# A change to a kernel

A Trainium2 kernel in raw Bass. Each change is traced through the code before it is run; then its result is given, and at the end why.

## The inputs

From the reference program:

~~~python
D_MODEL = 1024
BATCH = 1
SEQ = 256
DEPTH = 1
HEAD_DIM = 64
N_ATTN_HEADS = (D_MODEL // 2) // HEAD_DIM
ATTN_WIDTH = N_ATTN_HEADS * HEAD_DIM
MOBA_BLOCK = 256
MOBA_TOPK = 3
Q_CHUNK = 128
SGU_WIDTH = D_MODEL // 2
N_SGU_GROUPS = 8
SGU_GROUP_DIM = SGU_WIDTH // N_SGU_GROUPS
SGU_CHUNK = 128
D_FF = 4 * D_MODEL
N_MOD = 6
IN_WIDTH = 3 * ATTN_WIDTH + 2 * SGU_WIDTH + 2 * D_MODEL
EPS = 1e-6
_first_inputs = first_inputs
_narrow_inputs = first_inputs
DEPTH_2 = 2
GRID_W = 64
CTX_LEN = 256
MLA_HEADS = 8
Q_LORA = 256
KV_LORA = 128
QK_NOPE = 64
QK_ROPE = 32
V_HEAD = 64
QK_HEAD = QK_NOPE + QK_ROPE
ROPE_BASE = 10000.0
Q_BLOCK = 128
FNET_GROUPS = 4
FNET_GROUP_DIM = 64
FNET_C = FNET_GROUPS * FNET_GROUP_DIM
CONV_C = 256
CONV_W = 31
N_BRANCH = 3
PEER_HEADS = 8
N_KEYS = 128
N_EXPERTS = N_KEYS * N_KEYS
D_KEY = 128
PEER_TOPK = 16
PEER_CHUNK = 128
KV_IN = KV_LORA + QK_ROPE
REST_SPLITS = [Q_LORA, Q_LORA + FNET_C, Q_LORA + FNET_C + 2 * CONV_C]
def setup_inputs(seed=0):
    out = dict(first_inputs(seed))
    for name, value in second_inputs(seed + 1).items():
        if name != "x":
            out[name + "_2"] = value
    return out
def setup_inputs(seed=0):
    import zlib
    import numpy as np
    out = dict(_drawn_inputs(seed))
    spreads = {}
    factors = {'ctx_2': 8.0,
     'c_ctx_2': 8.0,
     'b_mod_2': 8.0,
     'g_norm1_2': 8.0,
     'g_ckv_2': 8.0,
     'w_ukv_2': 4.322,
     'g_cq_2': 8.0,
     'w_uq_2': 8.0,
     'g_qn_2': 8.0,
     'g_kn_2': 8.0,
     'b_dw_2': 8.0,
     'g_cln_2': 8.0,
     'b_cln_2': 8.0,
     'wb_attn_2': 4.219,
     'g_norm2_2': 8.0,
     'w_query_2': 3.843,
     'sub_keys_2': 3.848,
     'u_tab_2': 4.317,
     'v_tab_2': 3.868}
    for name, (base, spread) in spreads.items():
        noise = np.random.default_rng([zlib.crc32(name.encode()), seed]).standard_normal(out[name].shape)
        drawn = base * np.exp(spread * noise) if base else spread * noise
        out[name] = jnp.asarray(drawn.astype(out[name].dtype))
    for name, factor in factors.items():
        out[name] = (out[name] * factor).astype(out[name].dtype)
    return out
~~~

## The kernel

This version passes the check below. Parts that the changes do not touch are left out, as marked.

~~~python
import concourse.bass as bass
from concourse import mybir
from contextlib import ExitStack
P = 128
D = 1024
DT = D // P
SEQ = 256
TALL = 2 * SEQ
EPS = 1e-6
LAYERS = 2
HEADS1, HD1 = 8, 64
SGU_W, SGU_G = 512, 8
FF_Q = 4
MH, QK, NOPE, ROPE, VH = 8, 96, 64, 32, 64
KV_IN, Q_LORA, FN_C, CV_C, CV_W = 160, 256, 256, 256, 31
PAD = CV_W // 2
COL_ZF = KV_IN + Q_LORA
COL_ZC = COL_ZF + FN_C
COL_ZG = COL_ZC + 2 * CV_C
PH, NKEY, TOPK = 8, 128, 16
# ... lines 21 to 26 stand in the diff
STEPS = ["residue", "parts", "top 0", "top 1", "top 2", "top 3", "pairs 0", "pairs 1", "pairs 2", "pairs 3",
         "keys 0", "keys 1", "keys 2", "keys 3", "experts"]
VEC = {}
_at = 0
# ... lines 31 to 46 left out
def two_blocks_kernel(nc, A, out):
# ... lines 48 to 50 left out
    AX = mybir.AxisListType
    MUL, ADD, SUB = ALU.mult, ALU.add, ALU.subtract
    ctx = ExitStack()
    with ctx:
        def sb(name, shape, dt=f32):
            return ctx.enter_context(nc.sbuf_tensor(name, shape, dt))
        sems = {}
        def sem(name):
            if name not in sems:
                sems[name] = ctx.enter_context(nc.semaphore(name))
            return sems[name]
        X = sb("X", [P, DT, TALL])
        H = sb("H", [P, DT, SEQ])
        RING = 3
        W = sb("W", [P, RING, 4096])
# ... lines 66 to 72 stand in the diff
        gel = sb("gel", [P, SLOTS])
        idxT = sb("idxT", [P, 2, P], u32)
        gateT = sb("gateT", [P, 2, P])
        vec = sb("vec", [P, NVEC])
        ident = sb("ident", [P, P])
        ones = sb("ones", [P, P])
        tri = sb("tri", [P, P])
        dftc = sb("dftc", [P, 2, P])
        ropet = sb("ropet", [QK, 2, SEQ])
# ... lines 82 to 91 stand in the diff
        gs = sb("gs", [P, 2, DT])
        half = sb("half", [P, DT])
        lnh = sb("lnh", [P, 4])
        stat = sb("stat", [P, 4, 16])
        iotax = sb("iotax", [P, TOPK, TOPK], bf16)
        qroot = sb("qroot", [P, 16])
        qneg = sb("qneg", [P, 16])
        varb = sb("varb", [P, 512])
# ... lines 100 to 105 stand in the diff
                n *= s
            words = n if dt is None else (n + 1) // 2
            assert at + words <= ARENA
            ap = arena[0:parts, at:at + words]
# ... lines 110 to 121 left out
        MODBUF = 4
        def mod_chunk(i):
            j = i % MODBUF
            place = W[:, RING - 1, :] if j == MODBUF - 1 else UV[:, 4 * j:4 * j + 4, :].rearrange("p a b -> p (a b)")
            return place.rearrange("p (k n) -> p k n", n=512)
# ... lines 127 to 174 left out
        hres = view(4096, D)
        eqp = view(4096, PH, TOPK, TOPK, dt=bf16)
        hp3 = view(5120, D, dt=bf16)
# ... lines 178 to 193 left out
        hp1 = view(8720, D, dt=bf16)
        hp2 = view(9232, D, dt=bf16)
        NBANK, HB, YB = 8, 0, 4
        ps = ctx.enter_context(nc.psum_tensor("ps", [P, NBANK, 512], f32))
# ... lines 198 to 217 left out
        def mixer_chunks(tag):
# ... lines 219 to 230 left out
            for j in range(2):
                for b, (wb, kt) in enumerate([("wb_attn_2", 4), ("wb_fnet_2", 2), ("wb_conv_2", 2)]):
                    at = COL_ZG + b * D + j * 512
# ... lines 234 to 242 left out
        for j in range(2):
            for b, w in enumerate(("w_proj_attn", "w_proj_sgu")):
# ... lines 245 to 249 left out
        for what, q in FFN:
            for j in range(2):
                if what == "a":
                    chunk(("ffa", q, j), cols(rows(A["w_ff1"][0]), 2 * q + j), 8, 512)
                else:
                    chunk(("ffb", q, j), cols(rows(A["w_ff2"][0][q * D:(q + 1) * D, :]), j), 8, 512)
        mixer_chunks("x0")
        mixer_chunks("c1")
        mixer_chunks("x1")
        chunk_at = {c[0]: i for i, c in enumerate(chunks)}
# ... lines 260 to 268 left out
        SEGMENTS = [(0, 4 * PAIRS), (4 * PAIRS, 6 * PAIRS)]
        def in_h(n):
            return slice(n % 2 * P, n % 2 * P + P)
        def x_at(g):
            tok = 2 * g
            return tok if g < 4 * PAIRS else tok - 2 * SEQ + SEQ
# ... lines 275 to 277 left out
        def _(pe):
            mm = pe.matmul
# ... lines 280 to 283 left out
            def claim(name, b):
# ... lines 285 to 288 left out
                return ps[:, b, :]
            def bank(name):
                b = pool.pop(0)
                pool.append(b)
                return claim(name, b)
# ... lines 294 to 297 left out
            def full(last, name):
                group[name][0] = fulls[0]
                fulls[0] += 1
                last.then_inc(sem("psum_full"), 1)
# ... lines 302 to 307 left out
            def acc_mm(o, lhs, rhs):
                n = len(lhs)
                for k in range(n):
                    last = mm(o, lhs[k], rhs[k], start=(k == 0), stop=(k == n - 1))
                return last
            def feature(o, w, col, src, kt, m=P, first=False, c=slice(0, SEQ)):
                for k in range(kt):
                    if first:
                        pe.wait_ge(sem("h_ready"), h_base[0] + k + 1)
                    last = mm(o, w[:, k, col:col + m], src[:, k, c], start=(k == 0), stop=(k == kt - 1))
                return last
            def duo(name, w, at, src, kt, first=False):
                o = bank(name)
                for e in range(2):
                    last = feature(o[:, e * SEQ:(e + 1) * SEQ], w, at[e], src, kt, first=first and e == 0)
# ... lines 323 to 339 stand in the diff
                if r == 0 and f:
                    pe.wait_ge(sem("y_copied"), f)
                for tok in (2 * g, 2 * g + 1):
                    pe.wait_ge(sem(f"v_arrived{tok % SLOTS}"), 16 * (tok // SLOTS + 1))
                for tok in (2 * g, 2 * g + 1):
                    for hf in range(2):
                        q = GROUP * (2 * (tok % 2) + hf)
                        last = mm(ps[q:q + GROUP, YB, :], acts[:, tok % SLOTS, GROUP - 1 - r:2 * GROUP - 1 - r],
                                  Vs[:, tok % SLOTS, hf * 512:(hf + 1) * 512], start=(r == 0), stop=(r == GROUP - 1))
                last.then_inc(sem("outputs"), 1)
            def turn_back(f):
                pe.wait_ge(sem("y_copied"), f + 1)
                o = bank(("yt", f))
                for c in range(4):
                    last = pe.transpose(o[:, c * P:(c + 1) * P], yfill[:, c * P:(c + 1) * P], ident[:, :])
                full(last, ("yt", f))
            def visit(g):
                g0 = segment[0]
                spread(g)
                if g - 2 >= g0:
                    outputs(g - 2)
                if g - 3 >= g0 and (g - 3) % GROUP == GROUP - 1:
                    turn_back((g - 3) // GROUP)
            segment = [0, 0]
            def beat(key, us):
# ... lines 365 to 368 left out
                while owed[0] >= PACE and seen[0] < min(segment[1], PAIRS * ready[0]):
# ... lines 370 to 387 left out
            def close_stream(s):
# ... lines 389 to 392 left out
                turn_back(g1 // GROUP - 1)
                streaming[0] = False
                pe.wait_ge(sem("dots"), 2 * g1)
                pool.extend(range(YB + 1))
            pending = []
            def turn_rows():
                u = pending.pop(0)
                pe.wait_ge(sem("rows_copied"), u + 1)
                o = bank(("mt", u))
                for c in range(4):
                    last = pe.transpose(o[:, c * P:(c + 1) * P], yfill[:, c * P:(c + 1) * P], ident[:, :])
                full(last, ("mt", u))
            def modulation(u, flush=False):
                o = bank(("mr", u))
# ... lines 407 to 412 left out
                for kk in range(4):
                    for j in range(2):
                        for kh in range(2):
                            q = 32 * (2 * j + kh)
                            last = mm(o[q:q + 32, :], cond32[:, 4 * kh + kk, :], w[j][:, 4 * kh + kk, :], start=(kk == 0), stop=(kk == 3))
                full(last, ("mr", u))
# ... lines 419 to 492 left out
            def mixer_front(tag):
# ... lines 494 to 555 left out
                def key_sums(i):
                    pe.wait_ge(sem("head_squares"), nxt("head_squares"))
                    for e in range(2):
                        k = 2 * i + e
                        last = mm(sums[0:8, 0:SEQ], onecol[0:QK, 7 - k:15 - k], hsq[:, i % 2, e * SEQ:(e + 1) * SEQ], start=(k == 0), stop=(k == 7))
# ... lines 561 to 564 left out
                for i in range(5):
                    if i < 4:
                        o = bank((tag, "hp", i))
                        for e in range(2):
                            h = 2 * i + e
                            last = mm(o[0:NOPE, e * SEQ:(e + 1) * SEQ], wkv[:, 0, h * P:h * P + NOPE], ckv[:, :], start=True, stop=True)
                        full(last, (tag, "hp", i))
# ... lines 572 to 576 left out
                full(last, (tag, "hsum"))
                give_back((tag, "hsum"))
                mods_at(tag, "heads")
                if whole:
# ... lines 581 to 583 left out
                    for i in range(4, 9):
                        if i < 8:
                            o = bank((tag, "hp", i))
                            for e in range(2):
                                last = feature(o[0:QK, e * SEQ:(e + 1) * SEQ], wuq, (2 * i + e - 8) * QK, cq, 2, m=QK)
                            full(last, (tag, "hp", i))
                            if i == 7:
                                done_with_weights()
                        if i > 4:
                            pe.wait_ge(sem("head_squares"), nxt("head_squares"))
                            for e in range(2):
                                for t in range(2):
                                    k = 2 * (2 * (i - 5) + e) + t
                                    at = e * SEQ + t * P
                                    last = mm(sums[:, k:k + 1], hsq[:, (i - 1) % 2, at:at + P], onecol[0:QK, 7:8], start=True, stop=True)
# ... lines 599 to 601 left out
                    full(last, (tag, "qsum"))
# ... lines 603 to 605 left out
                for i in range(4):
                    o = bank((tag, "hb", i))
                    for e in range(2):
                        last = mm(o[0:QK, e * SEQ:(e + 1) * SEQ], ident[0:8, 2 * i + e:2 * i + e + 1].to_broadcast([8, QK]), hrs[:, :], start=True, stop=True)
                    full(last, (tag, "hb", i))
                    if tag[0] == "x":
                        o = bank((tag, "hr", i))
                        full(mm(o[0:QK, :], rotm[:, :], wide(qT[:, 2 * i:2 * i + 2, :]), start=True, stop=True), (tag, "hr", i))
# ... lines 614 to 617 left out
            def conv_sums(tag, name, signal, src):
                pe.wait_ge(sem(signal), nxt(signal))
                o = bank((tag, name))
                full(acc_mm(o[:, 0:SEQ], [ones[:, :]] * 2, [src[:, c, :] for c in range(2)]), (tag, name))
# ... lines 622 to 637 left out
            def hidden(n, claimed):
                for a in range(2):
                    o = claimed(("ht", n, a))
                    for k in range(4):
# ... lines 642 to 647 stand in the diff
                for e in range(4):
                    last = feature(o[:, e * P:(e + 1) * P], w, e * P, H, DT, first=first and e == 0, c=in_h(n))
                full(last, ("wq", n, u))
                if n % 2:
                    done_with_weights()
            def scores(n, a):
                pe.wait_ge(sem("query_ready"), 4 * (n // 2) + 2 * (n % 2) + a + 1)
                for p in range(2):
                    o = bank(("sc", n, a, p))
                    for hh in range(4):
                        h = 4 * a + hh
                        last = mm(o[:, hh * P:(hh + 1) * P], qp[64 * p:64 * p + 64, h, in_h(n)],
                                  keys[64 * p:64 * p + 64, h, :], start=True, stop=True)
                    full(last, ("sc", n, a, p))
                beat(("sc", n, a), 2.0)
            def routes(n, beside={}):
# ... lines 664 to 670 left out
                o = bank(("ij", n))
                pe.transpose(o[:, 0:P], eid, ident[:, :])
                full(pe.transpose(o[:, P:2 * P], gat.rearrange("p a b -> p (a b)"), ident[:, :]), ("ij", n))
                ready[0] = n + 1
                ready_at[n] = seen[0]
            def route_first(tag):
# ... lines 677 to 683 left out
                for u in range(2):
                    query(tag, n + 1, u)
                    beat(("wq", n + 1, u), 7.0)
                hidden(n, hold)
# ... lines 688 to 702 stand in the diff
                    duo(("in1", j, d), w, [(2 * d + e) * P for e in range(2)], H, DT, first=(j + d == 0))
                    beat(("in1", j, d), 7.0)
                done_with_weights()
            BESIDE = {"top 0": [lambda: norm("f", "n1")], "top 2": [lambda: first_products(0)], "pairs 2": [lambda: first_products(1)]}
            def first_block():
                for j in range(2, 5):
# ... lines 709 to 712 left out
                    for t in range(2):
                        o = bank(("in1", j, t))
                        full(acc_mm(o, [H[:, k, t * P:(t + 1) * P] for k in range(DT)], [w[:, k, :] for k in range(DT)]), ("in1", j, t))
                        beat(("in1", j, t), 7.0)
                    done_with_weights()
                def scores1(h, t):
                    r = slice((h % 2) * HD1, (h % 2) * HD1 + HD1)
# ... lines 720 to 723 left out
                for p in range(4):
                    o = bank(("sg", p))
                    for c in range(2):
                        last = mm(o[:, c * SEQ:(c + 1) * SEQ], vs1[:, c, p * P:(p + 1) * P], wide(wsg1[:, 2 * p:2 * p + 2, :]), start=True, stop=True)
                    full(last, ("sg", p))
# ... lines 729 to 753 left out
            stream("tile 0 done", max(seen[0], PAIRS + 2))
            route_first("x0")
            stream("tile 1 done", max(seen[0], 2 * PAIRS + 2))
            route_second("x0")
            stream("context done", max(seen[0], 2 * PAIRS + 4))
            mixer_front("c1")
# ... lines 760 to 765 left out
        def full_bank(eng, name):
            g, b = group[name]
            eng.wait_ge(sem("psum_full"), g + 1)
            return ps[:, b, :]
# ... lines 770 to 772 left out
        def _(sp):
            sp.dma_start(vec[:, :], A["vec"]).then_inc(sem("vec_loaded"), 16)
            sp.dma_start(ident[:, :], A["ident"]).then_inc(sem("ident_set"), 16)
            sp.dma_start(X[:, :, 0:SEQ], A["ctxT"]).then_inc(sem("ctx_loaded"), 16)
# ... lines 777 to 791 left out
            for i in range(2, len(chunks)):
                weight(i)
                what = chunks[i][0]
                if what == ("dft", "c0"):
                    sp.dma_start(X[:, :, SEQ:], A["xT"]).then_inc(sem("x_loaded"), 16)
                if what == ("in1", 3):
# ... lines 798 to 800 left out
                    for p in range(4):
                        for a in range(2):
                            sp.dma_start(bsg1[64 * a:64 * a + 64, p, :], A["b_sgu"][0, 2 * p + a:2 * p + a + 1, :].to_broadcast([64, P])).then_inc(sem("bsg_loaded"), 16)
# ... lines 804 to 807 left out
            sp.dma_start(out, X[:, :, SEQ:]).then_inc(sem("stored"), 16)
            sp.wait_ge(sem("stored"), 16)
        @block.vector
        def _(dve):
            nxt = counter()
            chain = [0]
            def link(ins):
                chain[0] += 1
                ins.then_inc(sem("dve_chain"), 1)
                dve.wait_ge(sem("dve_chain"), chain[0])
            def mean_square(name, v, n, p):
                link(dve.tensor_scalar(out=v, in0=p, scalar1=1.0 / n, scalar2=EPS, op0=MUL, op1=ADD))
            def rsqrt(v, r, tmp):
# ... lines 821 to 824 left out
                link(dve.scalar_tensor_tensor(out=r, in0=tmp, scalar=1.5, in1=r, op0=ADD, op1=MUL))
            segment, done = [0], []
            def dot(g):
# ... lines 828 to 834 stand in the diff
                n, t, j = 2 * g // P, 2 * g % P, 2 * g % SLOTS
                dve.wait_ge(sem("gelus"), g + 1)
                if g >= SLOTS // 2:
                    dve.wait_ge(sem("outputs"), g - SLOTS // 2 + 1)
                dve.tensor_tensor(out=acts[:, j:j + 2, GROUP - 1], in0=gel[:, j:j + 2], in1=gateT[:, n % 2, t:t + 2],
                                  op=MUL).then_inc(sem("acts"), 1)
            def add_outputs(f):
                at, l = x_at(f * GROUP), int(f >= 8)
                p = full_bank(dve, ("yt", f)).rearrange("p (c s h r) -> p c s h r", c=4, s=2, h=2)
                for k in range(DT):
                    x = X[:, k, at:at + FILL].rearrange("p (r s) -> p s r", s=2)
                    last = dve.scalar_tensor_tensor(out=x, in0=p[:, k % 4, :, k // 4, :],
                                                    scalar=mod2[:, l, 40 + k, at // SEQ:at // SEQ + 1], in1=x, op0=MUL, op1=ADD)
# ... lines 848 to 850 left out
            def visit(g):
# ... lines 852 to 855 left out
                if g - 3 >= segment[0] and (g - 3) % GROUP == GROUP - 1:
                    add_outputs((g - 3) // GROUP)
# ... lines 858 to 860 left out
            def close_stream(s):
# ... lines 862 to 864 left out
                add_outputs(g1 // GROUP - 1)
            pending = []
            def add_rows():
# ... lines 868 to 870 left out
                f = slice(8 * m, 8 * m + 8)
                if which == "ada":
                    dst = mod1[:, f].rearrange("p (j c) -> p j c", c=4)
                    link(dve.tensor_tensor(out=dst, in0=p[:, 0, :, :, 0], in1=V("b_ada")[:, f].rearrange("p (j c) -> p j c", c=4), op=ADD))
                    link(dve.tensor_tensor(out=dst, in0=p[:, 1, :, :, 0], in1=dst, op=ADD))
                else:
                    bias = V("b_mod", l)[:, f].rearrange("p (j c) -> p j c", c=4)
                    for s in range(2):
                        dst = mod2[:, l, f, s].rearrange("p (j c) -> p j c", c=4)
                        link(dve.tensor_tensor(out=dst, in0=p[:, 0, :, :, 1 + s], in1=bias, op=ADD))
                        link(dve.tensor_tensor(out=dst, in0=p[:, 1, :, :, 1 + s], in1=dst, op=ADD))
# ... lines 882 to 888 left out
            def mods_at(tag, place):
                if tag == "c0":
                    for u in MODS_AT.get(place, ()):
# ... lines 892 to 896 left out
            def prepare(tag, which):
# ... lines 898 to 902 left out
                link(dve.scalar_tensor_tensor(out=gs[:, i, :], in0=gates(tag, 4 if i else 1), scalar=1.0, in1=g, op0=ADD, op1=MUL))
                dve.sem_inc(sem("mod_ready"), 1)
            def norm(tag, which):
                c = COLS[tag]
                p = full_bank(dve, (tag, which))
                mean_square((tag, which), varb[:, 0:SEQ], D, p[:, 0:SEQ])
# ... lines 909 to 912 left out
                if which != "n3":
                    r = rstd[:, 0:SEQ].unsqueeze(1).to_broadcast([P, 2, SEQ])
                    for u in range(4):
                        dve.tensor_tensor(out=H[:, 2 * u:2 * u + 2, :], in0=X[:, 2 * u:2 * u + 2, c], in1=r, op=MUL).then_inc(sem("xn_ready"), 1)
# ... lines 917 to 986 left out
            def mixer_front(tag):
# ... lines 988 to 1087 left out
                def rotate(i):
# ... lines 1089 to 1091 left out
                    dve.tensor_tensor(out=p, in0=p, in1=ropet[NOPE:QK, 1, :].unsqueeze(1).to_broadcast(two), op=MUL)
                    link(dve.tensor_tensor(out=dst, in0=dst, in1=ropet[NOPE:QK, 0, :].unsqueeze(1).to_broadcast(two), op=MUL))
                    link(dve.tensor_tensor(out=dst, in0=dst, in1=p, op=ADD))
# ... lines 1095 to 1105 left out
            def conv_norm(tag):
                def centre():
# ... lines 1108 to 1110 left out
                    link(dve.tensor_tensor(out=acc, in0=acc, in1=mu.unsqueeze(1).to_broadcast([P, 2, SEQ]), op=SUB))
# ... lines 1112 to 1117 left out
                def scaled():
                    rsqrt(varb[:, 0:SEQ], rstd[:, 0:SEQ], mu)
                    link(dve.tensor_tensor(out=acc, in0=acc, in1=rstd[:, 0:SEQ].unsqueeze(1).to_broadcast([P, 2, SEQ]), op=MUL))
                    dve.sem_inc(sem("ln_ready"), 1)
                def silu():
                    dve.wait_ge(sem("ln_tanh"), nxt("ln_tanh"))
                    link(dve.scalar_tensor_tensor(out=wide(cv), in0=wide(csq), scalar=1.0, in1=wide(acc), op0=ADD, op1=MUL))
# ... lines 1125 to 1154 left out
            def keys_by_rank(a):
                link(dve.tensor_tensor(out=eqp, in0=posb[:, a, :, :].unsqueeze(2).to_broadcast(all4),
                                       in1=iotax[:, :, :].unsqueeze(1).to_broadcast(all4), op=ALU.is_equal))
                flat = eqp.rearrange("p h r s -> p h (r s)")
                link(dve.tensor_tensor(out=flat, in0=flat, in1=f4[:, :, a, :], op=MUL))
            def sum_ranks(a):
                for r in (8, 4, 2, 1):
                    o = eqp[:, :, 0:r, :] if r > 1 else ij[:, a, :, :].unsqueeze(2)
                    link(dve.tensor_tensor(out=o, in0=eqp[:, :, 0:r, :], in1=eqp[:, :, r:2 * r, :], op=ADD))
            def route(n, step):
                what, e = step.split()[0], int(step.split()[-1]) if " " in step else None
                if what == "residue":
                    for a in range(2):
                        dve.wait_ge(sem("part1"), 2 * n + a + 1)
                        p = full_bank(dve, ("ht", n, a))
                        link(dve.tensor_tensor(out=hres[:, a * 512:(a + 1) * 512], in0=p, in1=hp1[:, a * 512:(a + 1) * 512], op=SUB))
                        dve.sem_inc(free(("ht", n, a)), 1)
# ... lines 1172 to 1183 stand in the diff
                    if e == 3:
                        dve.tensor_copy(tixb, tix).then_inc(sem("ranked"), 1)
                elif what == "pairs":
                    if e == 0:
                        for i0, i1, js, at in ((0, 4, TOPK, 0), (4, TOPK, 4, 4 * TOPK)):
                            shape = [P, PH, i1 - i0, js]
                            last = dve.tensor_tensor(out=cand[:, :, at:at + (i1 - i0) * js].rearrange("p h (i j) -> p h i j", j=js),
                                                     in0=t4[:, :, 0, i0:i1].unsqueeze(3).to_broadcast(shape),
                                                     in1=t4[:, :, 1, 0:js].unsqueeze(2).to_broadcast(shape), op=ADD)
                        link(last)
                    sixteen_best(best, pos, cand, [(2 * e + i, 2 * e + i) for i in range(2)])
                    if e == 3:
                        link(dve.tensor_tensor(out=gat, in0=best, in1=best[:, :, 0:1].to_broadcast([P, PH, TOPK]), op=SUB))
# ... lines 1197 to 1206 left out
                        link(dve.tensor_scalar(out=few[:, 0, :], in0=few[:, 0, :], scalar1=-12.0, scalar2=None, op0=ADD))
                        link(dve.tensor_tensor(out=few, in0=few, in1=pf, op=SUB))
                        link(dve.tensor_tensor(out=few, in0=few, in1=late.unsqueeze(1).to_broadcast([P, 2, P]), op=MUL))
                        link(dve.tensor_tensor(out=posb.rearrange("p a b c -> p a (b c)"), in0=pf, in1=few, op=ADD))
                elif what == "keys":
# ... lines 1212 to 1217 left out
                    if e == 3:
                        link(dve.scalar_tensor_tensor(out=eid, in0=ij[:, 0, :, :].rearrange("p a b -> p (a b)"), scalar=float(NKEY),
                                                      in1=ij[:, 1, :, :].rearrange("p a b -> p (a b)"), op0=MUL, op1=ADD))
                        dve.wait_ge(sem("best_exp"), n + 1)
                        link(dve.tensor_reduce(out=gsum[:, 0, :], in_=gat, axis=AX.X, op=ADD))
                        link(dve.reciprocal(gsum[:, 1, :], gsum[:, 0, :]))
                        link(dve.tensor_tensor(out=gat, in0=gat, in1=gsum[:, 1, :].unsqueeze(2).to_broadcast([P, PH, TOPK]), op=MUL))
                        dve.sem_inc(sem("routed"), 1)
                elif what == "experts":
                    p = full_bank(dve, ("ij", n))
                    if n >= 2:
                        dve.wait_ge(sem("outputs"), PAIRS * (n - 1))
                    dve.tensor_scalar(out=idxT[:, n % 2, :], in0=p[:, 0:P], scalar1=float(n // 4 * NEXP), scalar2=None, op0=ADD)
                    link(dve.tensor_copy(gateT[:, n % 2, :], p[:, P:2 * P]))
# ... lines 1232 to 1236 left out
            def routes(n, at, beside={}):
                for step in STEPS[at:-1]:
# ... lines 1239 to 1274 left out
            def first_block():
# ... lines 1276 to 1278 left out
                link(dve.tensor_scalar(out=stat[:, 1, 0:2], in0=ssg1, scalar1=1.0 / SGU_W, scalar2=EPS, op0=MUL, op1=ADD))
# ... lines 1280 to 1282 left out
                dve.tensor_tensor(out=wsg1, in0=wsg1, in1=tri[:, :].unsqueeze(1).to_broadcast([P, SGU_G, P]), op=MUL)
# ... lines 1284 to 1291 left out
                for p4 in range(4):
                    p = full_bank(dve, ("sg", p4))
                    tmp = junk[:, p4 % 2, :]
                    for c in range(2):
                        for a in range(2):
                            rr = slice(64 * a, 64 * a + 64)
                            last = dve.scalar_tensor_tensor(out=tmp[rr, c * P:(c + 1) * P], in0=p[rr, c * SEQ + a * P:c * SEQ + (a + 1) * P],
                                                            scalar=V("g_sgu")[rr, p4:p4 + 1], in1=bsg1[rr, p4, :], op0=MUL, op1=ADD)
# ... lines 1300 to 1310 left out
                            beat("ffa", q, u)
                    else:
                        residual(lambda u: ("ffb", q, u), "f", gates("f", 5), SQ["f", "n3"] if q == FF_Q - 1 else None)
# ... lines 1314 to 1325 stand in the diff
                last = dve.tensor_scalar(out=cond[:, i, :], in0=V(name), scalar1=0.5, scalar2=None, op0=MUL)
            link(last)
            dve.sem_inc(sem("cond_half"), 1)
            dve.wait_ge(sem("cond_tanh"), 1)
            ct = condt[:, :].rearrange("p (a b) -> p a b", a=3)
            for i in range(3):
                last = dve.scalar_tensor_tensor(out=cond32[:, :, i], in0=ct[:, i, :], scalar=1.0, in1=cond[:, i, :], op0=ADD, op1=MUL)
# ... lines 1333 to 1347 left out
            mixer_front("c1")
# ... lines 1349 to 1356 left out
        def _(act):
            nxt = counter()
            link_no = [0]
            def link(ins):
                link_no[0] += 1
                ins.then_inc(sem("act_chain"), 1)
                act.wait_ge(sem("act_chain"), link_no[0])
            def A_(o, i, f=ACT.Copy, **kw):
                return act.activation(o, i, f, **kw)
            def evac(name, o, f=ACT.Copy, width=512, m=slice(0, P), **kw):
                p = full_bank(act, name)
                link(A_(o, p[m, 0:width], f, **kw))
                act.sem_inc(free(name), 1)
            segment, done = [0], []
            def copy_fill(f):
                act.wait_ge(sem("outputs"), GROUP * (f + 1))
                full_bank(act, ("yt", f - 1) if f else ("mt", len(MODS) - 1))
                A_(yfill[:, :], ps[:, YB, :]).then_inc(sem("y_copied"), 1)
            def gelu_of(g):
                j = 2 * g % SLOTS
                act.wait_ge(sem("dots"), 2 * g + 2)
                A_(gel[:, j:j + 2], dots[:, j:j + 2], ACT.Gelu_apprx_tanh).then_inc(sem("gelus"), 1)
            def visit(g):
                done.append(g)
                if g - 3 >= segment[0] and (g - 3) % GROUP == GROUP - 1:
                    copy_fill((g - 3) // GROUP)
# ... lines 1383 to 1387 left out
            def close_stream(s):
# ... lines 1389 to 1391 left out
                copy_fill(g1 // GROUP - 1)
# ... lines 1393 to 1399 left out
            def mods_at(tag, place):
                if tag == "c0":
                    for u in MODS_AT.get(place, ()):
                        modulation(u)
            def square(tag, which, u):
                A_(SQ[tag, which][:, 2 * u:2 * u + 2, :], X[:, 2 * u:2 * u + 2, COLS[tag]], ACT.Square).then_inc(sem("squares_ready"), 2)
# ... lines 1406 to 1408 left out
            def norm(tag, which):
# ... lines 1410 to 1413 left out
                if which != "n3":
                    i = int(which == "n2")
                    act.wait_ge(sem("mod_ready"), nxt("mod_ready"))
                    for k in range(DT):
                        at = 24 * i + k
                        if k % 2 == 0:
                            act.wait_ge(sem("xn_ready"), nxt("xn_ready"))
                        bias = mod1[:, at:at + 1] if tag == "f" else mod2[:, LAYER[tag], at, int(tag[0] == "x"):int(tag[0] == "x") + 1]
                        A_(H[:, k, :], H[:, k, :], ACT.Identity, bias=bias, scale=gs[:, i, k:k + 1]).then_inc(sem("h_ready"), 1)
                beat(tag, which, 1)
            def attention(tag, prob, pt, dst, nk, scale):
                kts = nk // P
                for i in range(16 + 5):
# ... lines 1427 to 1439 left out
                    if 0 <= i - 5 < 16 and (i - 5) % 2:
                        h = (i - 5) // 2
                        r = slice(64 * (h % 2), 64 * (h % 2) + 64)
                        evac((tag, "o", h), dst(h)[r], m=r, width=SEQ)
# ... lines 1444 to 1446 left out
            def merge(tag, branches, beside={}):
                for j in range(2):
                    for b in range(branches):
                        for d in range(2):
# ... lines 1451 to 1453 left out
                            evac(("zg", tag, j, b, d), wide(sig[:, 2 * d:2 * d + 2, :]), f=ACT.Tanh, scale=0.5)
# ... lines 1455 to 1465 left out
                    beat(*name_of(u))
            summed = [0]
            def mixer_front(tag):
# ... lines 1469 to 1476 stand in the diff
                    if tag == "x0":
                        act.wait_ge(sem("x_ready"), nxt("x_ready", 2))
                    square(tag, "n1", u)
# ... lines 1480 to 1498 left out
                else:
                    A_(k_of[NOPE:QK, :, :], p[NOPE:QK, SEQ:].unsqueeze(1).to_broadcast([ROPE, MH, SEQ]), ACT.Identity, scale=gk[NOPE:QK, :])
                A_(ckv, p[:, 0:SEQ])
                h4 = hsq.rearrange("p i (e t) -> p (i e) t", e=2)
                A_(h4[NOPE:QK, :, :], p[NOPE:QK, SEQ:].unsqueeze(1).to_broadcast([ROPE, 4, SEQ]), ACT.Square)
# ... lines 1504 to 1507 left out
                if whole:
# ... lines 1509 to 1514 left out
                    evac((tag, "zf"), wide(zft))
# ... lines 1516 to 1520 left out
                if whole:
                    for c in range(2):
                        evac((tag, "dt", c), g1f[:, c, :])
                        act.sem_inc(sem("dft_ready"), 1)
                    beat(tag, "dt")
                    evac((tag, "dc"), wide(fn))
# ... lines 1527 to 1529 left out
                for t in range(2):
                    evac((tag, "v", t), v_of[:, t, :])
                beat(tag, "v")
                mods_at(tag, "v")
                if own:
                    act.wait_ge(sem("kr_turned"), nxt("kr_turned"))
                    A_(kx[NOPE:QK, :, :], krg[NOPE:QK, :].unsqueeze(1).to_broadcast([ROPE, MH, SEQ]))
                def heads(i):
                    m, g = (slice(0, NOPE), gk) if i < 4 else (slice(0, QK), gq)
# ... lines 1539 to 1587 left out
            def hidden(n):
                for a in range(2):
                    p = full_bank(act, ("ht", n, a))
                    A_(hp1[:, a * 512:(a + 1) * 512], p).then_inc(sem("part1"), 1)
# ... lines 1592 to 1597 stand in the diff
                act.sem_inc(free(("wq", n, u)), 1)
                act.sem_inc(sem("query_ready"), 1)
                beat("wq", n, u)
            def scores(n, a):
# ... lines 1602 to 1607 left out
            def routes(n, beside={}):
                for step in STEPS[2:-1]:
                    if step == "pairs 0":
                        act.wait_ge(sem("ranked"), n + 1)
                        A_(tixe, tixb.unsqueeze(3).to_broadcast([P, 16, TOPK, TOPK])).then_inc(sem("ranks_spread"), 1)
# ... lines 1613 to 1620 left out
            def route_first(tag):
# ... lines 1622 to 1626 left out
                    scores(n, u)
                for u in range(2):
                    query(n + 1, u)
                hidden(n)
# ... lines 1631 to 1652 stand in the diff
                    square("f", "n1", u)
                norm("f", "n1")
            BESIDE = {"top 0": [first_norm], "top 2": [lambda: first_products([0])], "pairs 2": [lambda: first_products([1])]}
            def first_products(these):
                for j in these:
                    for t in range(2):
                        name, two = ("in1", j, t), slice(2 * t, 2 * t + 2)
                        if j == 0:
                            evac(name, wide(q1[:, two, :]), scale=HD1 ** -0.5)
                        elif j == 1:
                            evac(name, wide(k1[:, two, :]))
                        elif j == 2:
                            evac(name, v1[:, t, :])
                        elif j == 3:
                            evac(name, wide(u1[:, two, :]), f=ACT.Gelu_apprx_tanh)
                        else:
                            evac(name, vs1[:, t, :], f=ACT.Gelu_apprx_tanh)
# ... lines 1670 to 1676 left out
            def first_block():
# ... lines 1678 to 1686 left out
                for what, q in FFN:
                    if what == "a":
                        for u in range(4):
                            two = wide(ff[q % 2][:, 2 * u:2 * u + 2, :])
                            evac(("ffa", q, u), two, f=ACT.Relu)
# ... lines 1692 to 1712 left out
            mixer_front("c1")
# ... lines 1714 to 1721 left out
        def _(pool):
# ... lines 1723 to 1737 left out
            def gather_u(g):
                if 2 * g % P == 0:
                    pool.wait_ge(sem("idx_ready"), 2 * g // P + 1)
                for tok in (2 * g, 2 * g + 1):
                    j = tok % SLOTS
                    if tok >= SLOTS:
                        pool.wait_ge(sem("dots"), tok - SLOTS + 1)
# ... lines 1745 to 1767 left out
def kernel(**inputs):
# ... lines 1769 to 1810 left out
    for a in range(2):
        for i in range(8):
            lo = NOPE + 16 * a + i
# ... lines 1814 to 1826 left out
~~~

## The check

Each version is built for the chip and then run in the instruction-level simulator with its race detector on. The run must end, and the outputs must be finite and agree with the reference within bounds. A version can fail by a data race, a semaphore race, a deadlock, NaN or inf, wrong values, a read of memory that it has not written, or a refusal by the build. The simulator fills memory that was never written with NaN and refuses most reads of bytes that still belong to an earlier tile.

## Change 1, to the kernel above

~~~diff
--- before.py
+++ after.py
@@ -21,6 +21,7 @@
 NEXP = NKEY * NKEY
 SLOTS = 6
 GROUP = 32
+BATCH = 8
 PAIRS = P // 2
 FILL = 64
 PACE = 6.8
@@ -66,7 +67,7 @@
         KC = sb("KC", [QK, MH, SEQ])
         VC = sb("VC", [P, 2, 512])
         UV = sb("UV", [P, 2 * SLOTS, D])
-        hs = sb("hs", [96, 2, 4, D], bf16)
+        hs = sb("hs", [P, 2, PAIRS // BATCH, 512], bf16)
         acts = sb("acts", [P, SLOTS, 2 * GROUP - 1])
         yfill = sb("yfill", [P, 512])
         dots = sb("dots", [P, SLOTS])
@@ -82,10 +83,10 @@
         rotm = sb("rotm", [QK, QK])
         gqk = sb("gqk", [QK, 2 * LAYERS])
         iota16 = sb("iota16", [P, TOPK])
-        selb = sb("selb", [96, 32], bf16)
+        selb = sb("selb", [P, BATCH], bf16)
+        place = sb("place", [P, 16 * 32 + 2 * BATCH], bf16)
         cond = sb("cond", [P, 3, DT])
         condt = sb("condt", [P, 3 * DT])
-        cond32 = sb("cond32", [P, DT, 32])
         mod1 = sb("mod1", [P, 48])
         mod2 = sb("mod2", [P, LAYERS, 48, 2])
         onecol = sb("onecol", [P, 15])
@@ -100,6 +101,7 @@
         rstd = sb("rstd", [P, 512])
         ARENA = 10240
         arena = sb("arena", [P, ARENA])
+        cond32 = gateT[:, :, :].rearrange("p a b -> p (a b)").rearrange("p (k c) -> p k c", c=32)
         def view(at, *shape, dt=None, parts=P):
             n = 1
             for s in shape:
@@ -323,17 +325,15 @@
                 full(last, name)
             streaming, seen, ready, owed = [False], [0], [0], [0.0]
             def spread(g):
-                for tok in (2 * g, 2 * g + 1):
-                    n, t = tok // P, tok % P
-                    if t == 0:
-                        pe.wait_ge(sem("hs_ready"), n + 1)
-                    if tok >= 2:
-                        pe.wait_ge(sem("dots"), tok - 1)
-                    one = selb[:, t % GROUP:t % GROUP + 1].to_broadcast([96, P])
-                    for hf in range(2):
-                        last = mm(ps[:, HB + 2 * (tok % 2) + hf, :], one,
-                                  hs[:, n % 2, t // GROUP, hf * 512:(hf + 1) * 512], start=True, stop=True)
-                    last.then_inc(sem("spread"), 1)
+                n, s, u = g // PAIRS, g % PAIRS // BATCH, g % BATCH
+                if u == 0:
+                    pe.wait_ge(sem("hs_ready"), PAIRS // BATCH * n + s + 1)
+                if g:
+                    pe.wait_ge(sem("dots"), 2 * g)
+                for r in range(4):
+                    q = slice(32 * r, 32 * r + 32)
+                    last = mm(ps[:, HB + r, :], selb[q, u:u + 1].to_broadcast([32, P]), hs[q, n % 2, s, :], start=True, stop=True)
+                last.then_inc(sem("spread"), 1)
             def outputs(g):
                 f, r = g // GROUP, g % GROUP
                 pe.wait_ge(sem("acts"), g + 1)
@@ -642,6 +642,17 @@
                         last = pe.transpose(o[:, k * P:(k + 1) * P], H[:, 4 * a + k, in_h(n)], ident[:, :])
                     full(last, ("ht", n, a))
                 beat(("ht", n), 6.0)
+            def rows_by_pair(n):
+                pe.wait_ge(sem("parts_ready"), n + 1)
+                for s in range(PAIRS // BATCH):
+                    o = bank(("hs", n, s))
+                    for i, part in enumerate((hp1, hp2, hp3)):
+                        for r in range(4):
+                            tok, hf = r // 2, r % 2
+                            at = 32 * (8 * tok + s) + (2 - i) * BATCH
+                            last = mm(o[32 * r:32 * r + 32, :], place[:, at:at + 32], part[:, hf * 512:(hf + 1) * 512],
+                                      start=(i == 0), stop=(i == 2))
+                    full(last, ("hs", n, s))
             def query(tag, n, u, first=False):
                 w = weights(("wq", tag, u))
                 o = bank(("wq", n, u))
@@ -688,15 +699,18 @@
                 routes(n)
                 for a in range(2):
                     give_back(("ht", n, a))
+                rows_by_pair(n)
             def route_second(tag, beside={}):
                 n = TILE_OF[tag] + 1
                 if tag == "c0":
                     hidden(n, bank)
+                    rows_by_pair(n)
                 for a in range(2):
                     scores(n, a)
                 routes(n, beside)
                 if tag != "c0":
                     hidden(n, bank)
+                    rows_by_pair(n)
             def first_products(j):
                 w = weights(("in1", j))
                 for d in range(2):
@@ -828,7 +842,7 @@
                 for tok in (2 * g, 2 * g + 1):
                     j, b = tok % SLOTS, HB + 2 * (tok % 2)
                     dve.wait_ge(sem(f"u_arrived{j}"), 16 * (tok // SLOTS + 1))
-                    dve.wait_ge(sem("spread"), tok + 1)
+                    dve.wait_ge(sem("spread"), g + 1)
                     dve.scalar_tensor_tensor(out=Us[:, j, :], in0=ps[:, b:b + 2, :].rearrange("p a b -> p (a b)"), scalar=1.0,
                                              in1=Us[:, j, :], op0=MUL, op1=MUL, accum_out=dots[:, j:j + 1]).then_inc(sem("dots"), 1)
             def act_of(g):
@@ -1172,12 +1186,7 @@
                     dve.sem_inc(sem("residue"), 1)
                 elif what == "parts":
                     dve.wait_ge(sem("part2"), n + 1)
-                    link(dve.tensor_tensor(out=hp3, in0=hres, in1=hp2, op=SUB))
-                    for i, part in enumerate((hp1, hp2, hp3)):
-                        for g in range(4):
-                            last = dve.tensor_copy(hs[32 * i:32 * i + 32, n % 2, g, :], part[32 * g:32 * g + 32, :])
-                    link(last)
-                    dve.sem_inc(sem("hs_ready"), 1)
+                    dve.tensor_tensor(out=hp3, in0=hres, in1=hp2, op=SUB).then_inc(sem("parts_ready"), 1)
                 elif what == "top":
                     dve.wait_ge(sem("scores_ready"), 4 * n + 2 * (e // 2 + 1))
                     sixteen_best(top, tix, sc, [(i, i) for i in range(4 * e, 4 * e + 4)])
@@ -1314,12 +1323,20 @@
                 norm("f", "n3")
             dve.memset(ones[:, :], 1.0).then_inc(sem("ones_set"), 1)
             dve.memset(acts[:, :, :], 0.0)
-            dve.memset(cond32[:, :, :], 0.0)
+            dve.memset(gateT[:, :, :], 0.0)
             link(dve.memset(onecol[:, :], 0.0))
             link(dve.memset(onecol[:, 7:8], 1.0))
             dve.wait_ge(sem("ident_set"), 16)
-            for i in range(3):
-                last = dve.tensor_copy(selb[32 * i:32 * i + 32, :], ident[0:32, 0:32])
+            link(dve.memset(place[:, :], 0.0))
+            by_pair = ident[:, :].rearrange("p (s u t) -> p t s u", u=BATCH, t=2)
+            for t in range(2):
+                to = place[:, 256 * t + 2 * BATCH:256 * t + 2 * BATCH + 256].rearrange("p (s c) -> p s c", c=32)[:, :, 0:BATCH]
+                dve.tensor_copy(to, by_pair[:, t, :, :])
+            for r in range(4):
+                q = slice(32 * r, 32 * r + 32)
+                hi, mid, lo = [ident[q, at:at + BATCH] for at in range(32 * r, 32 * r + 3 * BATCH, BATCH)]
+                link(dve.tensor_tensor(out=selb[q, :], in0=hi, in1=mid, op=ADD))
+                last = dve.tensor_tensor(out=selb[q, :], in0=selb[q, :], in1=lo, op=ADD)
             last.then_inc(sem("sel_ready"), 1)
             dve.wait_ge(sem("vec_loaded"), 16)
             for i, name in enumerate(("c", "c_ctx_2", "c_2")):
@@ -1469,8 +1486,6 @@
                 l, whole, own = LAYER[tag], tag in WHOLE, tag[0] == "x"
                 if tag == "c0":
                     act.wait_ge(sem("ctx_loaded"), 16)
-                if tag == "c1":
-                    act.wait_ge(sem("hs_ready"), 4)
                 if tag[1] == "1":
                     act.wait_ge(sem("added"), 4 if tag == "c1" else 8)
                 for u in range(4):
@@ -1592,6 +1607,10 @@
             def second_part(n):
                 act.wait_ge(sem("residue"), n + 1)
                 A_(hp2, hres).then_inc(sem("part2"), 1)
+            def rows_by_pair(n):
+                for s in range(PAIRS // BATCH):
+                    evac(("hs", n, s), hs[:, n % 2, s, :])
+                    act.sem_inc(sem("hs_ready"), 1)
             def query(n, u):
                 p = full_bank(act, ("wq", n, u))
                 link(A_(qp[:, 4 * u:4 * u + 4, in_h(n)], p.rearrange("p (e t) -> p e t", e=4)))
@@ -1631,22 +1650,23 @@
                 beat("ht", n)
                 routes(n)
                 second_part(n)
+                rows_by_pair(n)
             def route_second(tag, beside={}):
                 n = TILE_OF[tag] + 1
                 act.wait_ge(sem("idx_ready"), n)
                 if tag == "c0":
-                    act.wait_ge(sem("hs_ready"), n)
                     hidden(n)
                     second_part(n)
                     beat("ht", n)
+                    rows_by_pair(n)
                 for a in range(2):
                     scores(n, a)
                 routes(n, beside)
                 if tag != "c0":
-                    act.wait_ge(sem("hs_ready"), n)
                     hidden(n)
                     second_part(n)
                     beat("ht", n)
+                    rows_by_pair(n)
             def first_norm():
                 act.wait_ge(sem("x_loaded"), 16)
                 for u in range(4):
~~~

### Trace

1. Hunks in order.
   - Constants: `BATCH = 8`.
   - Buffers: `hs` goes from [96, 2, 4, D] to [P, 2, 8, 512]; `selb` becomes [P, 8]; `place` [P, 528] bf16 is new; `cond32` becomes a view of `gateT`.
   - PE `spread(g)`: four K=32 matmuls per pair into banks HB+0..3, one `spread` increment, waits on `hs_ready` and `dots`.
   - PE `rows_by_pair(n)`: new, eight pool banks ("hs", n, s), called in `route_first` and `route_second`.
   - DVE `dot`: `spread` threshold is g + 1.
   - DVE "parts": writes only `hp3`, increments `parts_ready`.
   - DVE setup: `gateT` memset, `place` and `selb` built from `ident`.
   - ACT: three `hs_ready` waits removed; `rows_by_pair` evacuates to `hs`, incrementing `hs_ready` eight times per tile.

2. Space. `hs` was 2*4*1024*2 = 16384 bytes and is 2*8*512*2 = 16384. `place` adds 1056, `selb` drops from 64 to 16, `cond32` frees 1024. The net is -16 bytes, about zero with padding. The `gateT` view has 2*128 = 256 = 8*32 words. Closed.

3. Do the columns of `place` pick the right rows? `by_pair[p, t, s, u]` is one at p = 16s+2u+t, copied to column 256t+16+32s+u. `rows_by_pair` takes `at = 32 * (8 * tok + s) + (2 - i) * BATCH`, so the one is at m = 8i+u.
   - tok 0, s 0, i 0: window 16..47, ones at 16..23, m 0..7; the next block begins at 48.
   - s 3, i 1: window 104..135, ones at 112..119, m 8..15.
   - tok 1, s 7, i 2: window 480..511, ones at 496..503, m 16..23.
   - Highest window: tok 1, s 7, i 0 ends at 528, the exact width.

   The neighbour at s-1 would be at m = 8i+u-32, negative. Rows 24..31 of each quadrant get zeros, so every row of the bank is written, and `evac` copies all 128 partitions. Each row holds one bf16 part, so rounding back to bf16 loses nothing.

4. `selb`: for r = 2, `range(64, 88, 8)` gives 64, 72, 80: three slices. Row 64+u, 72+u and 80+u carry ones in column u. Both SBUF inputs start in quadrant r. The second add reads `selb[q, :]` after a `link`. `place` is copied after its linked memset. The first reader of `place` waits on `parts_ready`, raised much later on DVE. Closed.

5. Matmul legality and banks. In `rows_by_pair` the operands are bf16 [128, 32] and [128, 512], with output at partitions 32r. Loop order is i outside, r inside, so four groups are open in one bank, but in four different quadrants. The Trainium skill's PSUM page says `first_mm` clears bank times quadrant, so the groups are independent. In `spread`, stationary and moving operands both start at 32r with 32 rows; the TensorE page allows tile positions 0/32/64/96. Different row tiles of one tiling mode must not write one bank and quadrant without synchronization between them: r = 0..3 write banks HB+0..3, one each. Closed.

6. `spread` counts. g = 0: batch 0, `hs_ready` 1, no dots wait. g = 9: s 1, u 1, dots 18. g = 64: n 1, s 0, `hs_ready` 9. g = 383: n 5, s 7, u 7, dots 766. `dot(g)` for even tok reads banks 0,1 (r 0,1: tok 0, halves 0,1), for odd tok banks 2,3, and waits g+1. The single increment is on the last matmul, and matmuls complete in program order by the TensorE page. The old second token already waited for 2g dots, so for the pair as a whole no stronger wait appears.

7. Is `hs` overwritten under a reader? Tile 2 writes slot 0, read for tile 0. `stream("tile 0 done", max(seen[0], PAIRS + 2))` puts spread(63) on PE before `route_first("x0")`, and each ACT evacuation waits on `psum_full` from a later PE matmul. "tile 1 done" does the same for tile 3. Closed.

8. `hp1`, `hp2`, `hp3` are now read by PE. Does the removed `act.wait_ge(sem("hs_ready"), n)` leave ACT's next write of `hp1` unordered? ACT must finish its eight evacuations of tile n-1 first, the last waiting for the group that contains the last reads. The same covers "c1". For DVE after "parts" in `route_second("c0")`: "top" waits on `scores_ready`, raised by ACT, whose `scores` follow `rows_by_pair`. `hp3` of the next tile waits on `part2`, also after the ACT evacuations. The arena views at lines 178 to 193 are left out; on the printed order the writes come after these waits.

9. Can PE block itself? `routes(n)` sets `ready[0] = n + 1`. In `route_first`, only `give_back` stands between that and `rows_by_pair`, without a beat. In `route_second` for "x0", `hidden(n, bank)` ends with `beat(("ht", n), 6.0)`, before `rows_by_pair(3)`. A visit there with g >= 192 would wait for `hs_ready` 25, whose matmuls come later on PE: a hang. Is 192 reached? Before `route_first("x0")` finishes, `seen` is capped at 64*2 = 128; the next stream makes it 130. The remaining 62 pairs at `PACE` 6.8 need about 420 us of beats within one routing. The printed beats are 2.0 per scores group and 6.0; those in `routes` are left out. The following target, 2*64+4 = 132, suggests the count is usually far below 192. Not shown to be reached. For "c0", `rows_by_pair(1)` precedes `routes(1)`, so no such gap.

10. Cross-engine order. PE in `rows_by_pair` waits for `parts_ready`; DVE needs `part2`; ACT issues `second_part` before its `rows_by_pair`. In `route_first` the "ij" transposes come earlier on PE, so DVE "experts" is not waiting on the new matmuls. With three pool banks in streaming, bank s+3 waits for the free that ACT gives at evacuation s, in the same order. No cycle.

11. `cond32` on `gateT`: the memset clears all 256 words, `cond32` columns 0..2 are filled later, and DVE's first `gateT` copy waits for ("ij", 0). The printed `mods_at` calls act only for "c0" in the mixer, before that transpose in PE order. The modulation weights also sit in `UV`, which the gather of tile 0 overwrites after `idx_ready`. So modulation reads precede the overwrite on the printed lines; lines 407 to 492 are partly left out. Local uses of the name `place` are a function variable and a parameter, so the buffer `place` is not rebound on printed lines.

12. Weighing. No certain fault was found. The riskiest access is PE's read of `hp3` after DVE moves on, closed by ACT's evacuations before `scores_ready`. Left over are the beat in `hidden` with `ready` already raised (possible hang, count appears far off) and unseen modulation places. The forecast is a pass.

Verdict before the run: it passes the check (chance of passing: 74 in 100).

### Result

The version passed the check. It also gave the right result on a Trainium2 chip.

## Why change 1 passed

A near version was refused by the build:

~~~text
ValueError: Not accumulating in float32! This might be a precision bug. Fix or silence `with nc.allow_low_precision(reason=...):`
  line 1841, in kernel: two_blocks_kernel(nc, A, out)
  line 824, in two_blocks_kernel: @block.vector
  line 1337, in _: last = dve.tensor_reduce(out=selb[32 * r:32 * r + 32, :], in_=three.rearrange("p (i u) -> p u i", u=BATCH), axis=AX.X, op=ADD)
~~~

From that version to this one:

~~~diff
--- before.py
+++ after.py
@@ -1334,6 +1334,8 @@
                 dve.tensor_copy(to, by_pair[:, t, :, :])
             for r in range(4):
-                three = ident[32 * r:32 * r + 32, 32 * r:32 * r + 3 * BATCH]
-                last = dve.tensor_reduce(out=selb[32 * r:32 * r + 32, :], in_=three.rearrange("p (i u) -> p u i", u=BATCH), axis=AX.X, op=ADD)
+                q = slice(32 * r, 32 * r + 32)
+                hi, mid, lo = [ident[q, at:at + BATCH] for at in range(32 * r, 32 * r + 3 * BATCH, BATCH)]
+                link(dve.tensor_tensor(out=selb[q, :], in0=hi, in1=mid, op=ADD))
+                last = dve.tensor_tensor(out=selb[q, :], in0=selb[q, :], in1=lo, op=ADD)
             last.then_inc(sem("sel_ready"), 1)
             dve.wait_ge(sem("vec_loaded"), 16)
~~~

The place where the near version broke at build time is how `selb` is formed. It is declared `sb("selb", [P, BATCH], bf16)`, and each quadrant needs three 8-column slices of `ident` summed into it. The near version did this with `dve.tensor_reduce(out=selb[...], ..., op=ADD)`, and the builder refused it: "Not accumulating in float32!". The rule comes from the message: an add reduction with a bf16 output is refused unless `allow_low_precision` silences it. The values were exact, since each row and column meets at most a single one, but the check did not accept the form on that account.

This version uses two `tensor_tensor` adds: `link(dve.tensor_tensor(out=selb[q, :], in0=hi, in1=mid, op=ADD))`, then the add of `lo`. The build accepted both with a bf16 output. The `link` is what orders the second add's read of `selb` after the first add's write; the VectorE page says a same-engine read-after-write is not safe without such a wait. Without that link: not run.

At run time the new layout holds because `place` windows put pair u of part i on row 8i+u, `selb` column u picks rows u, 8+u and 16+u of each quadrant, and `spread` gives each row tile its own bank, `HB + r`.

The trace in hindsight. The forecast was right. Step 4 walked the `selb` adds and named the `link` between them, which is the line pair that differs from the refused version; it did not raise the accumulation dtype as a risk. Steps 3, 5 and 6 closed the layout, bank and count risks, and the counts recompute.

In step 11 the words "the memset clears all 256 words" agree with `gateT` at 2*128. 

Step 8 rested partly on the left-out arena views, step 9 on left-out beats and an estimate of 62 pairs at 6.8, step 11 on partly left-out modulation lines. The pass shows that the hang doubted in step 9 and the overlap in step 11 did not occur.

To carry over. When a sum into a bf16 tile is built on VectorE, check whether it is a `tensor_reduce` add, which the builder refused here for a bf16 output, or elementwise adds, and that a wait stands between chained adds.
